# A change to a kernel

A Trainium2 kernel in Tile for eight cores. Each change is traced through the code before it is run; then its result is given, and at the end why.

## The inputs

From the reference program:

~~~python
D_MODEL = 1024
BATCH = 1
SEQ = 2048
DEPTH = 1
PLE_DIM = 256
GM_HEADS = 8
GM_HEAD_DIM = 64
GM_WIDTH = GM_HEADS * GM_HEAD_DIM
GM_CHUNK = 128
ML_HEADS = 4
ML_HEAD_DIM = 128
ML_WIDTH = ML_HEADS * ML_HEAD_DIM
ML_CHUNK = 128
QK_CONV = 4
FFN_CONV = 3
D_FF = 2816
D_MIX = GM_WIDTH + ML_WIDTH
IN_COLS = 2 * GM_WIDTH + 4 * ML_WIDTH + 2 * ML_HEADS
EPS = 1e-6
kernel_name = "hymba_style_gmlp_mlstm_hybrid"
_first_inputs = setup_float32
_narrow_inputs = setup_float32
~~~

The reference program's inputs, by name, type and shape, before any split over the cores:

~~~text
x: bfloat16 [1, 2048, 1024]
p: bfloat16 [1, 1, 2048, 256]
g_mix: bfloat16 [1, 1024]
w_in: bfloat16 [1, 1024, 3080]
gm_ln_g: bfloat16 [1, 512]
gm_ln_b: bfloat16 [1, 512]
gm_ws: bfloat16 [1, 8, 128, 128]
gm_bs: bfloat16 [1, 8, 128]
ml_conv_w: bfloat16 [1, 4, 1024]
ml_conv_b: bfloat16 [1, 1024]
ml_b_i: bfloat16 [1, 4]
ml_b_f: bfloat16 [1, 4]
ml_norm_g: bfloat16 [1, 512]
w_out: bfloat16 [1, 1024, 1024]
g_ffn: bfloat16 [1, 1024]
w_up: bfloat16 [1, 1024, 5632]
ffn_conv_w: bfloat16 [1, 3, 5632]
ffn_conv_b: bfloat16 [1, 5632]
w_down: bfloat16 [1, 2816, 1024]
g_ple: bfloat16 [1, 1024]
w_ple_gate: bfloat16 [1, 1024, 1024]
w_ple: bfloat16 [1, 256, 1024]
g_final: bfloat16 [1024]
~~~

## The kernel

This version passes the check below. Parts that the changes do not touch are left out, as marked.

~~~python
import math
import numpy as np
import concourse.bass as bass
from concourse import mybir
from concourse.libnrt import PhysicalAddress, get_dma_mask_from_physical, logical_to_physical_core_id
DT = mybir.dt
BF, F32, I32 = DT.bfloat16, DT.float32, DT.int32
AF = mybir.ActivationFunctionType
ALU = mybir.AluOpType
AX = mybir.AxisListType
EPS = 1e-6
T = 256
# ... lines 13 to 24 left out
def kernel(tc, ins, outs):
    nc = tc.nc
    table = nc.inline_tensor(_core_table(), name="core_table")
    with (
        tc.sbuf_pool(name="wring", bufs=1) as wp,
        tc.sbuf_pool(name="consts", bufs=1) as cp,
        tc.sbuf_pool(name="acts", bufs=1) as ap,
        tc.sbuf_pool(name="work", bufs=2) as kp,
        tc.psum_pool(name="ps", bufs=1) as pp,
    ):
        env = dict(tc=tc, nc=nc, ins=ins, outs=outs, table=table, wp=wp, cp=cp, ap=ap, kp=kp, pp=pp)
        _body(**env)
def _body(tc, nc, ins, outs, table, wp, cp, ap, kp, pp):
    V, S, G, PE = nc.vector, nc.scalar, nc.gpsimd, nc.tensor
    def mm_ps(shape, name):
# ... lines 40 to 45 stand in the diff
        y = kp.tile([128, n], I32, name=nm + "_y", tag="rs_y", bufs=2)
        xh = kp.tile([128, n], F32, name=nm + "_xh", tag="rs_xh", bufs=2)
        a = kp.tile([128, n], F32, name=nm + "_a", tag="rs_a", bufs=2)
        V.tensor_scalar(out=y[:], in0=x.bitcast(I32), scalar1=1, scalar2=None, op0=ALU.logical_shift_right)
        V.tensor_scalar(out=xh[:], in0=x, scalar1=-0.5, scalar2=None, op0=ALU.mult)
        V.tensor_scalar(out=y[:], in0=y[:], scalar1=-1.0, scalar2=float(0x5F3759DF), op0=ALU.mult, op1=ALU.add)
        yf = y[:].bitcast(F32)
        for it in range(2):
            if n == 1:
                V.scalar_tensor_tensor(out=a[:], in0=yf, scalar=xh[:], in1=yf, op0=ALU.mult, op1=ALU.mult)
            else:
                V.tensor_tensor(out=a[:], in0=yf, in1=yf, op=ALU.mult)
                V.tensor_tensor(out=a[:], in0=a[:], in1=xh[:], op=ALU.mult)
            V.scalar_tensor_tensor(out=out if it == 1 else yf, in0=a[:], scalar=1.5, in1=yf, op0=ALU.add, op1=ALU.mult)
    D = nc.sync.dma_start
    def bc_load(name, src, eng, tag=None):
        t = cp.tile([128, src.shape[-1]], BF, name=name, tag=tag or name)
        eng.dma_start(out=t[:], in_=src.partition_broadcast(128))
# ... lines 64 to 79 stand in the diff
    xf = ins["x"].rearrange("b s d -> (b s) d")
    for c in range(2):
        D(out=x[:, c, :], in_=xf[bass.ds(pid * T + 128 * c, 128), :])
    hrow = (pid * T + 2045) % 2048
    D(out=xh[0:3, :], in_=xf[bass.ds(hrow, 3), :])
    ctab = cp.tile([128, 32], F32, name="ctab")
    D(out=ctab[:], in_=table[bass.ds(pid, 1), :].rearrange("a b -> (a b)").partition_broadcast(128))
    def w_tile(name):
        return wp.tile([128, 4096], BF, name=name, tag="W", bufs=NW)
    def load_in(name, c0):
        t = w_tile(name)
        v = t[:].rearrange("p (k c) -> p k c", k=8)
# ... lines 92 to 97 stand in the diff
    wo = load_in("wo", 2560)
    wgv = load_in("wgv", 512)
    ws = cp.tile([128, 8, 128], BF, name="ws", tag="ws")
    D(out=ws[:], in_=ins["gm_ws"].rearrange("o h t s -> t (o h) s"))
    wu = load_in("wu", 0)
    lnb = bc_load("lnb", ins["gm_ln_b"][0], nc.sync)
    bsb = cp.tile([128, 4, 128], BF, name="bsb")
    bsv = ins["gm_bs"].rearrange("o (j i) t -> (o i) j t", i=2)
    for i in range(2):
        D(out=bsb[64 * i : 64 * i + 64, :, :], in_=bsv[i].partition_broadcast(64))
    idf = cp.tile([128, 128], F32, name="idf")
    G.memset(idf[:], 1.0)
    G.affine_select(out=idf[:], in_=idf[:], pattern=[[-1, 128]], compare_op=ALU.is_equal, fill=0.0, base=0, channel_multiplier=1)
    idb = cp.tile([128, 128], BF, name="idb")
    G.tensor_copy(idb[:], idf[:])
    cst = cp.tile([128, 2], F32, name="cst")
    LNS = math.log(128 ** -0.5)
    G.memset(cst[:, 0:1], LNS)
    ones4 = cp.tile([4, 256], F32, name="ones4")
    G.memset(ones4[:], 1.0)
    far = cp.tile([128, 128], BF, name="far")
    G.memset(far[:], 0.0)
    G.affine_select(out=far[:], in_=far[:], pattern=[[1, 128]], compare_op=ALU.is_ge, fill=1.0e30, base=0, channel_multiplier=-1)
    va = ap.tile([128, 2, 4, 129], BF, name="va")
    G.memset(va[:], 1.0)
    sel = cp.tile([68, 4, 128], BF, name="sel")
    split = cp.tile([68, 2, 256], BF, name="split")
    G.memset(sel[:], 0.0)
    for b in range(3):
        G.affine_select(out=sel[:], in_=sel[:], pattern=[[-1, 4], [0, 128]], compare_op=ALU.not_equal, fill=1.0, base=-32 * b, channel_multiplier=1)
    G.memset(split[:], 0.0)
    CW = 4 * 129
    ab_s = ap.tile([4, 2], F32, name="ab_s")
    ab_r = ap.tile([4, 8, 2], F32, name="ab_r")
    mine = ap.tile([128, CW], BF, name="mine")
    every = ap.tile([128, 8, CW], BF, name="every", tag="every")
    halo_s = ap.tile([128, 16], BF, name="halo_s")
    halo_r = ap.tile([128, 8, 16], BF, name="halo_r")
# ... lines 136 to 143 stand in the diff
        def sumsq(xin, ss, rows, n, nm):
            jk = kp.tile([128, 512], BF, name="%s_jk%d" % (nm, n), tag="jk", bufs=2)
            S.activation(jk[0:rows, :], xin[:, 512 * n : 512 * n + 512], AF.Square, accum_out=ss[0:rows, n : n + 1])
        def ss_tile(nm):
            return kp.tile([128, 2], F32, name=nm + "_ss", tag="ss", bufs=3)
        def inv_rms(ss, nm):
            v = kp.tile([128, 2], F32, name=nm + "_v", tag="nv", bufs=2)
            V.tensor_scalar(out=v[:, 0:1], in0=ss[:, 0:1], scalar1=1.0 / 1024, scalar2=EPS, op0=ALU.mult, op1=ALU.add)
            V.scalar_tensor_tensor(out=v[:, 1:2], in0=ss[:, 1:2], scalar=1.0 / 1024, in1=v[:, 0:1], op0=ALU.mult, op1=ALU.add)
            rs = kp.tile([128, 1], F32, name=nm + "_rs", tag="rs", bufs=3)
            rsqrt(rs[:], v[:, 1:2], 1, nm)
            return rs
        def norm_T(xin, rs, rows, gain, dst, nm):
            h = kp.tile([128, 1024], BF, name=nm + "_h", tag="h", bufs=2)
            for n in range(2):
                sl = slice(512 * n, 512 * n + 512)
                V.scalar_tensor_tensor(out=h[0:rows, sl], in0=xin[:, sl], scalar=rs[0:rows, :], in1=gain[0:rows, sl], op0=ALU.mult, op1=ALU.mult)
            for n in range(2):
                ps = tp_ps([128, 4, 128], BF, "%s_tp%d" % (nm, n))
# ... lines 163 to 174 stand in the diff
        for c in range(2):
            ss = ss_tile("n0%d" % c)
            for n in range(2):
                sumsq(x[:, c, :], ss, 128, n, "n0%d" % c)
            sss.append(ss)
        ssh = ss_tile("n0h")
# ... lines 181 to 199 stand in the diff
        gi, za, zm, lf, bt, at, mc = gt("gi"), gt("za"), gt("zm"), gt("lf"), gt("bt"), gt("at"), gt("mc")
        V.tensor_scalar(out=zm[:], in0=psg[0:4, 256:512], scalar1=bif32[:, 1:2], scalar2=0.0, op0=ALU.add, op1=ALU.min)
        V.tensor_scalar(out=za[:], in0=psg[0:4, 256:512], scalar1=bif32[:, 1:2], scalar2=0.0, op0=ALU.add, op1=ALU.max)
        V.tensor_tensor(out=za[:], in0=zm[:], in1=za[:], op=ALU.subtract)
        S.activation(za[:], za[:], AF.Exp)
        S.activation(za[:], za[:], AF.Ln, bias=1.0)
        V.tensor_scalar(out=gi[:], in0=psg[0:4, 0:256], scalar1=bif32[:, 0:1], scalar2=None, op0=ALU.add)
        V.tensor_tensor(out=lf[:], in0=zm[:], in1=za[:], op=ALU.subtract)
        V.tensor_tensor_scan(out=bt[:], data0=ones4[:], data1=lf[:], initial=0.0, op0=ALU.mult, op1=ALU.add)
        V.tensor_tensor(out=at[:], in0=gi[:], in1=bt[:], op=ALU.subtract)
        V.tensor_tensor_scan(out=mc[:], data0=at[:], data1=at[:], initial=-3.0e38, op0=ALU.max, op1=ALU.max)
        aw = gt("aw")
        V.tensor_scalar(out=aw[:], in0=at[:], scalar1=mc[:, 255:256], scalar2=None, op0=ALU.subtract)
        V.tensor_copy(ab_s[:, 0:1], mc[:, 255:256])
        V.tensor_copy(ab_s[:, 1:2], bt[:, 255:256])
        n_ab = send(ab_r[:], ab_s[:], s_ab)
        diag = ap.tile([128, 32, 128], BF, name="diag", tag="diag")
        for i in range(4):
            for j in range(4):
                n = 8 * j + 4 + i
                V.tensor_scalar(out=diag[:, n, :], in0=idb[:], scalar1=pcol[:, n : n + 1], scalar2=None, op0=ALU.mult)
        for i in range(4):
            for j in range(4):
                n = 8 * j + i
                G.tensor_scalar(out=diag[:, n, :], in0=idb[:], scalar1=pcol[:, n : n + 1], scalar2=None, op0=ALU.mult)
        G.memset(yr[0][:].rearrange("p a b -> p (a b)").bitcast(F32), 0.0)
        def proj(w, i, nm):
            ps = mm_ps([128, 512], nm)
            for k in range(8):
                PE.matmul(ps[:, 0:259], lhsT=w[:, k, 128 * i : 128 * i + 128], rhs=hT[:, k, :], start=(k == 0), stop=(k == 7))
            raw = kp.tile([128, 259], BF, name=nm + "_r", tag="raw", bufs=4)
            S.copy(raw[:], ps[:, 0:259])
            return raw
        def conv_mm(raw, blk, nm):
            ps = mm_ps([128, 512], nm + "_c")
            for j in range(4):
                PE.matmul(ps[:, 0:256], lhsT=diag[:, 8 * j + blk, :], rhs=raw[:, j : j + 256], start=(j == 0), stop=(j == 3))
            return ps
        def conv_act(ps, blk):
            S.activation(qkT[:, blk, :], ps[:, 0:256], AF.Silu, bias=pcol[:, 32 + blk : 33 + blk])
        def rows_mm(w, c, nm):
            ps = mm_ps([128, 512], "%s%d" % (nm, c))
            for k in range(8):
                PE.matmul(ps[:], lhsT=hT[:, k, 3 + 128 * c : 131 + 128 * c], rhs=w[:, k, :], start=(k == 0), stop=(k == 7))
            return ps
        def v_tile(c):
            ps = rows_mm(wv, c, "v")
            V.tensor_copy(va[:, c, :, 0:128], ps[:].rearrange("p (h e) -> p h e", h=4))
# ... lines 248 to 254 left out
        for i, src in enumerate((aw, at)):
# ... lines 256 to 269 left out
        for hp in range(2):
# ... lines 271 to 275 left out
        n_state = send(every[:], mine[:], s_state)
        V.tensor_scalar(out=tok[:].rearrange("p c h -> p (c h)"), in0=pst[:, 8:16], scalar1=LNS, scalar2=None, op0=ALU.add)
        cc.wait_inc(s_ab, n_ab, acquire=[ab_r[:]])
        sb = kp.tile([4, 8], F32, name="sb", bufs=1)
        V.tensor_tensor(out=sb[:], in0=ab_r[:, :, 1], in1=ctab[0:4, 0:8], op=ALU.mult)
        for j in range(6, -1, -1):
            V.tensor_tensor(out=sb[:, j : j + 1], in0=sb[:, j : j + 1], in1=sb[:, j + 1 : j + 2], op=ALU.add)
        L = kp.tile([4, 8], F32, name="L", bufs=1)
        V.tensor_tensor(out=L[:], in0=ab_r[:, :, 0], in1=sb[:], op=ALU.add)
        pneg = kp.tile([4, 8], F32, name="pneg", bufs=1)
        V.tensor_scalar(out=pneg[:], in0=ctab[0:4, 0:8], scalar1=-1.0, scalar2=1.0e30, op0=ALU.add, op1=ALU.mult)
        V.tensor_tensor(out=L[:], in0=L[:], in1=ctab[0:4, 0:8], op=ALU.mult)
        V.tensor_tensor(out=L[:], in0=L[:], in1=pneg[:], op=ALU.add)
        M0 = kp.tile([4, 1], F32, name="M0", bufs=1)
        V.tensor_reduce(out=M0[:], in_=L[:], op=ALU.max, axis=AX.X)
        V.tensor_tensor(out=M0[:], in0=M0[:], in1=sb[:, 0:1], op=ALU.max)
        V.tensor_scalar(out=L[:], in0=L[:], scalar1=M0[:], scalar2=None, op0=ALU.subtract)
        mt, iw, nf, rem = gt("mt"), gt("iw"), gt("nf"), gt("rem")
        mid = kp.tile([4, 256], BF, name="mid", bufs=1)
        V.tensor_scalar(out=mt[:], in0=mc[:], scalar1=M0[:], scalar2=None, op0=ALU.max)
        V.tensor_tensor(out=nf[:], in0=bt[:], in1=mt[:], op=ALU.add)
        V.tensor_copy(split[0:4, 0, :], mt[:])
        V.tensor_tensor(out=rem[:], in0=mt[:], in1=split[0:4, 0, :], op=ALU.subtract)
# ... lines 299 to 316 stand in the diff
        Wd = kp.tile([4, 4, 8], F32, name="Wd", bufs=1)
        V.tensor_tensor(out=Wd[:], in0=Wr[:].unsqueeze(1).to_broadcast([4, 4, 8]), in1=idf[0:4, 0:4].unsqueeze(2).to_broadcast([4, 4, 8]), op=ALU.mult)
        V.tensor_copy(split[0:4, 1, :], iw[:])
        V.tensor_tensor(out=split[32:36, 1, :], in0=iw[:], in1=split[0:4, 1, :], op=ALU.subtract)
        fl = kp.tile([128, 2, 4], F32, name="fl", bufs=1)
# ... lines 322 to 327 stand in the diff
            PE.matmul(pm[:, 0:128], lhsT=idb[:], rhs=far[:], start=False, stop=True)
            PE.matmul(pm[:, 256:384], lhsT=sel[:, i, :], rhs=split[:, 0, 128:256], start=True, stop=False)
            PE.matmul(pm[:, 256:384], lhsT=idb[:], rhs=far[:], start=False, stop=True)
            S.activation(E[:, i, 0:256], pm[:, 0:256], AF.Exp, scale=-1.0, bias=tok[:, 0, i : i + 1])
            S.activation(E[:, i, 256:384], pm[:, 256:384], AF.Exp, scale=-1.0, bias=tok[:, 1, i : i + 1])
        def scores(i):
            ps = mm_ps([128, 512], "sT%d" % i)
            PE.matmul(ps[:, 0:256], lhsT=kT[:, i, 0:128], rhs=qT[:, i, :], start=True, stop=True)
            PE.matmul(ps[:, 256:384], lhsT=kT[:, i, 128:256], rhs=qT[:, i, 128:256], start=True, stop=True)
            V.tensor_tensor(out=P[:, i, :], in0=ps[:, 0:384], in1=E[:, i, :], op=ALU.mult)
        def scaled_q(i):
# ... lines 339 to 384 stand in the diff
            t0 = w_tile("wout%d" % i)
            for h in range(2):
                G.tensor_copy(t0[0:1, 2048 * h : 2048 * h + 1], every[0:1, 0, 0:1])
            t = t0[:].rearrange("p (k c) -> p k c", k=4)
            D(out=t[:, 0:2, :], in_=w_out[:, 4 * i : 4 * i + 2, :])
            D(out=t[:, 2:4, :], in_=w_out[:, 4 * i + 2 : 4 * i + 4, :])
            wout.append(t)
        g_ffn = bc_load("g_ffn", ins["g_ffn"][0], nc.sync)
        frow = cp.tile([128, 2, 128], BF, name="frow")
        fcw = ins["ffn_conv_w"].rearrange("o j (i p) -> (o j i) p", p=128)
        D(out=frow[0:88, 0, :], in_=fcw[0:88, :])
        D(out=frow[0:44, 1, :], in_=fcw[88:132, :])
        D(out=frow[44:88, 1, :], in_=ins["ffn_conv_b"].rearrange("o (i p) -> (o i) p", p=128))
        pt = ap.tile([128, 2, 256], BF, name="pt")
        D(out=pt[:], in_=ins["p"].rearrange("o b (c p) d -> p (o b c) d", p=128))
        wple = cp.tile([128, 2, 1024], BF, name="wple")
# ... lines 401 to 430 stand in the diff
            for k in range(8):
# ... lines 432 to 486 stand in the diff
        for j in range(4):
            for i in range(2):
                PE.matmul(ps[64 * i : 64 * i + 64, j, :], lhsT=lnb[:, 128 * j + 64 * i : 128 * j + 64 * i + 64], rhs=wsT[:, 2 * j + i, :], start=True, stop=True)
        V.tensor_tensor(out=Bc[:], in0=ps[:], in1=bsb[:], op=ALU.add)
        for j in range(4):
            ps = mm_ps([128, 2, 128], "mx%d" % j)
            for c in range(2):
                for i in range(2):
                    PE.matmul(ps[64 * i : 64 * i + 64, c, :], lhsT=vh[:, c, 128 * j + 64 * i : 128 * j + 64 * i + 64], rhs=wsT[:, 2 * j + i, :], start=True, stop=True)
            m = kp.tile([128, 2, 128], F32, name="m%d" % j, tag="t1", bufs=8)
            V.scalar_tensor_tensor(out=m[:], in0=ps[:], scalar=pcol[:, 44 + j : 45 + j], in1=Bc[:, j, :].unsqueeze(1).to_broadcast([128, 2, 128]), op0=ALU.mult, op1=ALU.add)
            G.tensor_tensor(out=mixT[:, j, :], in0=m[:].rearrange("p c t -> p (c t)"), in1=uT[:, j, :], op=ALU.mult)
        ple = ap.tile([128, 2, 1024], BF, name="ple")
        pT = ap.tile([128, 2, 2, 128], BF, name="pT")
        ps = tp_ps([128, 4, 128], BF, "p_tp")
        for c in range(2):
            for k in range(2):
                PE.transpose(ps[:, 2 * c + k, :], pt[:, c, 128 * k : 128 * k + 128], idb[:])
        S.copy(pT[:].rearrange("p c k t -> p (c k) t"), ps[:])
        fcol = cp.tile([128, 4, 44], F32, name="fcol")
        for i in range(2):
            ps = tp_ps([128, 128], BF, "frow_tp%d" % i)
            PE.transpose(ps[:, 0:88], frow[0:88, i, :], idb[0:88, 0:88])
            S.copy(fcol[:, 2 * i : 2 * i + 2, :].rearrange("p a b -> p (a b)"), ps[:, 0:88])
        def ple_tile(c, n):
            ps = mm_ps([128, 512], "ple%d%d" % (c, n))
            for k in range(2):
                PE.matmul(ps[:], lhsT=pT[:, c, k, :], rhs=wple[:, k, 512 * n : 512 * n + 512], start=(k == 0), stop=(k == 1))
            S.activation(ple[:, c, 512 * n : 512 * n + 512], ps[:], AF.Copy, scale=0.5)
        ple_tile(0, 0)
        ple_tile(0, 1)
        n1ss = {}
        def out_proj(c):
            n1ss[c] = ss_tile("n1%d" % c)
            for n in range(2):
                ps = mm_ps([128, 512], "wo%d%d" % (c, n))
                for k in range(8):
# ... lines 524 to 550 stand in the diff
        hs = kp.tile([128, 16], F32, name="hs", bufs=1)
        V.tensor_reduce(out=hs[:], in_=ht[:], op=ALU.add, axis=AX.X)
        V.tensor_copy(h2T[:, :, 0:2], hs[:].rearrange("p (k t) -> p k t", k=8))
        aTs = [ap.tile([128, n, 256], BF, name="aT%d" % j, tag=tg) for j, (n, tg) in enumerate(((6, "E"), (6, "P"), (8, "qkT"), (2, "uT")))]
        aT = [t[:, j, :] for t in aTs for j in range(t.shape[1])]
        for i in range(22):
            cv = []
            for s in range(2):
# ... lines 559 to 562 left out
                else:
                    ps = mm_ps([128, 512], "up%d_%d" % (i, s))
                    up(i, s, ps, 0, 258)
                t = kp.tile([128, 256], F32, name="fc%d_%d" % (i, s), tag="t1", bufs=8)
                S.activation(t[:], ps[:, 2:258], AF.Identity, bias=fcol[:, 3, ci : ci + 1], scale=fcol[:, 2, ci : ci + 1])
                for j in (1, 0):
                    V.scalar_tensor_tensor(out=t[:], in0=ps[:, j : j + 256], scalar=fcol[:, j, ci : ci + 1], in1=t[:], op0=ALU.mult, op1=ALU.add)
                cv.append(t)
            sa = kp.tile([128, 256], F32, name="sa%d" % i, tag="t1", bufs=8)
            S.activation(sa[:], cv[0][:], AF.Silu)
            G.tensor_tensor(out=aT[i], in0=sa[:], in1=cv[1][:], op=ALU.mult)
# ... lines 574 to 606 stand in the diff
            return ss
        def final(c, ss):
# ... lines 609 to 615 stand in the diff
        with in_order():
            down(0, 0, s20)
            down(0, 1, s20)
            rs = inv_rms(s20, "n20")
            down(1, 0, s21)
# ... lines 621 to 628 stand in the diff
~~~

## The check

Each version is built for the chip and then run in the instruction-level simulator with its race detector on. The run must end, and the outputs must be finite and agree with the reference within bounds. A version can fail by a data race, a semaphore race, a deadlock, NaN or inf, wrong values, a read of memory that it has not written, or a refusal by the build. The simulator fills memory that was never written with NaN and refuses most reads of bytes that still belong to an earlier tile. Tile gives a tile its slot at its first write; tiles of one tag take their slots in the order in which the code first writes them, while other ready work may be reordered; a deadlock over slots is found when the kernel is built.

## Change 1, to the kernel above

~~~diff
--- before.py
+++ after.py
@@ -40,6 +40,10 @@
         return pp.tile(shape, F32, name=name, tag="mm", bufs=6)
     def in_order():
         return tc.manual_schedule(engines={mybir.EngineType.PE})
+    def warm(n, nm):
+        ps = pp.tile([128, 512], F32, name=nm, tag="tp", bufs=2)
+        for _ in range(n):
+            PE.matmul(ps[:], lhsT=hot[:, 0:128], rhs=hot[:], start=True, stop=True)
     def tp_ps(shape, dtype, name):
         return pp.tile(shape, dtype, name=name, tag="tp", bufs=2)
     def rsqrt(out, x, n, nm):
@@ -64,16 +68,10 @@
         return t
     w_in = ins["w_in"].rearrange("o (k p) c -> p (o k) c", p=128)
     prow = cp.tile([128, 128], BF, name="prow")
-    g_mix = bc_load("g_mix", ins["g_mix"][0], S)
-    S.dma_start(out=prow[0:32, :], in_=ins["ml_conv_w"].rearrange("o j (i p) -> (o j i) p", p=128))
-    S.dma_start(out=prow[32:40, :], in_=ins["ml_conv_b"].rearrange("o (i p) -> (o i) p", p=128))
-    S.dma_start(out=prow[40:44, :], in_=ins["ml_norm_g"].rearrange("o (i p) -> (o i) p", p=128))
-    S.dma_start(out=prow[44:48, :], in_=ins["gm_ln_g"].rearrange("o (i p) -> (o i) p", p=128))
-    wgate = cp.tile([128, 8, 8], BF, name="wgate")
-    S.dma_start(out=wgate[:], in_=w_in[:, :, 3072:3080])
-    bif = cp.tile([4, 2], BF, name="bif")
-    S.dma_start(out=bif[:, 0:1], in_=ins["ml_b_i"].rearrange("o h -> h o"))
-    S.dma_start(out=bif[:, 1:2], in_=ins["ml_b_f"].rearrange("o h -> h o"))
+    hot = cp.tile([128, 512], BF, name="hot")
+    V.memset(hot[:], 0.0)
+    jk0 = kp.tile([128, 512], BF, name="jk0", tag="jk", bufs=2)
+    S.activation(jk0[:, 0:1], hot[:, 0:1], AF.Square)
     x = ap.tile([128, 2, 1024], BF, name="x")
     xh = ap.tile([128, 1024], BF, name="xh", tag="uT")
     pid = nc.sync.partition_id()
@@ -92,6 +90,16 @@
         D(out=v[:, 0:4, :], in_=w_in[:, 0:4, c0 : c0 + 512])
         D(out=v[:, 4:8, :], in_=w_in[:, 4:8, c0 : c0 + 512])
         return v
+    D(out=prow[0:32, :], in_=ins["ml_conv_w"].rearrange("o j (i p) -> (o j i) p", p=128))
+    D(out=prow[32:40, :], in_=ins["ml_conv_b"].rearrange("o (i p) -> (o i) p", p=128))
+    D(out=prow[40:44, :], in_=ins["ml_norm_g"].rearrange("o (i p) -> (o i) p", p=128))
+    D(out=prow[44:48, :], in_=ins["gm_ln_g"].rearrange("o (i p) -> (o i) p", p=128))
+    D(out=prow[48:56, :], in_=ins["g_mix"].rearrange("o (i p) -> (o i) p", p=128))
+    wgate = cp.tile([128, 8, 8], BF, name="wgate")
+    D(out=wgate[:], in_=w_in[:, :, 3072:3080])
+    bif = cp.tile([4, 2], BF, name="bif")
+    D(out=bif[:, 0:1], in_=ins["ml_b_i"].rearrange("o h -> h o"))
+    D(out=bif[:, 1:2], in_=ins["ml_b_f"].rearrange("o h -> h o"))
     wk = load_in("wk", 1536)
     wv = load_in("wv", 2048)
     wq = load_in("wq", 1024)
@@ -136,8 +144,8 @@
     yr = [ap.tile([128, 8, 1024], BF, name="yr%d" % c) for c in range(2)]
     grp = [list(range(8))]
     shared = [ab_r[:], every[:], halo_r[:], yr[0][:], yr[1][:]]
-    with tc.collective(replica_groups=grp, shared_outs=shared, sems=5) as cc:
-        s_ab, s_state, s_halo, s_y0, s_y1 = cc.sems
+    with tc.collective(replica_groups=grp, shared_outs=shared, sems=7) as cc:
+        s_ab, s_state, s_halo, *s_y = cc.sems
         def send(dst, src, sem):
             return cc.remote_dma_broadcast_einops(dst, src, remote_sem=sem, repeat="R p f -> S p R f")
         hT = ap.tile([128, 8, 259], BF, name="hT", tag="hT")
@@ -163,12 +171,19 @@
                 for k in range(4):
                     o = 512 * n + 128 * k
                     PE.transpose(ps[:, k, 0:rows], h[0:rows, o : o + 128], idb[0:rows, 0:rows])
-                if rows < 128:
-                    V.tensor_scalar(out=dst[:, 4 * n : 4 * n + 4, :], in0=ps[:, :, 0:rows], scalar1=ctab[:, 16:17], scalar2=None, op0=ALU.mult)
-                elif n == 0:
+                if n == 0:
                     V.tensor_copy(dst[:, 0:4, :], ps[:])
                 else:
                     S.copy(dst[:, 4:8, :], ps[:])
+        def norm0_T(xin, rs, rows, gcol, dst, nm):
+            h = kp.tile([128, 1024], BF, name=nm + "_h", tag="h", bufs=2)
+            V.tensor_scalar(out=h[0:rows, :], in0=xin, scalar1=rs[0:rows, :], scalar2=None, op0=ALU.mult)
+            for n in range(2):
+                ps = tp_ps([128, 4, 128], BF, "%s_tp%d" % (nm, n))
+                for k in range(4):
+                    o = 512 * n + 128 * k
+                    PE.transpose(ps[:, k, 0:rows], h[0:rows, o : o + 128], idb[0:rows, 0:rows])
+                V.tensor_tensor(out=dst[:, 4 * n : 4 * n + 4, :], in0=ps[:, :, 0:rows], in1=gcol[:, 4 * n : 4 * n + 4].unsqueeze(2).to_broadcast([128, 4, rows]), op=ALU.mult)
         order = tc.manual_schedule(engines={mybir.EngineType.PE, mybir.EngineType.Activation})
         order.__enter__()
         sss = []
@@ -181,19 +196,22 @@
         V.memset(ssh[:], 1.0)
         for n in range(2):
             sumsq(xh[0:3, :], ssh, 3, n, "n0h")
-        pcol = cp.tile([128, 48], F32, name="pcol")
+        pcol = cp.tile([128, 56], F32, name="pcol")
+        warm(8, "warm0")
         ps = tp_ps([128, 128], BF, "prow_tp")
-        PE.transpose(ps[:, 0:48], prow[0:48, :], idb[0:48, 0:48])
+        PE.transpose(ps[:, 0:56], prow[0:56, :], idb[0:56, 0:56])
+        V.tensor_copy(pcol[:], ps[:, 0:56])
+        ghalo = cp.tile([128, 8], F32, name="ghalo")
+        V.tensor_scalar(out=ghalo[:], in0=pcol[:, 48:56], scalar1=ctab[:, 16:17], scalar2=None, op0=ALU.mult)
         for c in range(2):
             rs = inv_rms(sss[c], "n0%d" % c)
-            norm_T(x[:, c, :], rs, 128, g_mix, hT[:, :, 3 + 128 * c : 131 + 128 * c], "n0%d" % c)
-        V.tensor_copy(pcol[:], ps[:, 0:48])
+            norm0_T(x[:, c, :], rs, 128, pcol[:, 48:56], hT[:, :, 3 + 128 * c : 131 + 128 * c], "n0%d" % c)
         psg = mm_ps([128, 512], "psg")
         for j in (1, 0):
             for k in range(8):
                 PE.matmul(psg[0:4, 256 * j : 256 * j + 256], lhsT=wgate[:, k, 4 * j : 4 * j + 4], rhs=hT[:, k, 3:259], start=(k == 0), stop=(k == 7))
         rs = inv_rms(ssh, "n0h")
-        norm_T(xh[0:3, :], rs, 3, g_mix, hT[:, :, 0:3], "n0h")
+        norm0_T(xh[0:3, :], rs, 3, ghalo, hT[:, :, 0:3], "n0h")
         bif32 = cp.tile([4, 2], F32, name="bif32")
         V.tensor_copy(bif32[:], bif[:])
         gt = lambda n: kp.tile([4, 256], F32, name=n, tag="t1", bufs=8)
@@ -299,18 +317,19 @@
         V.tensor_copy(mid[:], rem[:])
         V.tensor_copy(split[32:36, 0, :], rem[:])
         V.tensor_tensor(out=split[64:68, 0, :], in0=rem[:], in1=mid[:], op=ALU.subtract)
-        oth = ap.tile([128, 2, 512], BF, name="oth")
-        def o_tile(c):
-            ps = rows_mm(wo, c, "o")
-            S.activation(oth[:, c, :], ps[:], AF.Tanh, scale=0.5)
+        G.affine_select(out=ws[:], in_=ws[:], pattern=[[0, 8], [-1, 128]], compare_op=ALU.is_ge, fill=0.0, base=0, channel_multiplier=1)
         conv_act(conv_mm(raws[0], 0, "q0"), 0)
         raws.append(proj(wq, 2, "q2"))
         conv_act(conv_mm(raws[1], 1, "q1"), 1)
         raws.append(proj(wq, 3, "q3"))
         conv_act(conv_mm(raws[2], 2, "q2"), 2)
-        o_tile(0)
+        wsT = cp.tile([128, 8, 128], BF, name="wsT")
+        for n in range(2):
+            ps = tp_ps([128, 4, 128], BF, "ws_tp%d" % n)
+            for i in range(4):
+                PE.transpose(ps[:, i, :], ws[:, 4 * n + i, :], idb[:])
+            V.tensor_copy(wsT[:, 4 * n : 4 * n + 4, :], ps[:])
         conv_act(conv_mm(raws[3], 3, "q3"), 3)
-        o_tile(1)
         Wr = kp.tile([4, 8], F32, name="Wr", bufs=1)
         S.activation(Wr[:], L[:], AF.Exp)
         S.activation(iw[:], mt[:], AF.Exp, scale=-1.0, bias=M0[:])
@@ -322,6 +341,7 @@
         E = ap.tile([128, 4, 384], BF, name="E")
         P = ap.tile([128, 4, 384], BF, name="P")
         qs = ap.tile([128, 4, 256], BF, name="qs")
+        oth = ap.tile([128, 2, 512], BF, name="oth")
         def decay(i):
             pm = mm_ps([128, 512], "mt%d" % i)
             PE.matmul(pm[:, 0:256], lhsT=sel[:, i, :], rhs=split[:, 0, :], start=True, stop=False)
@@ -339,46 +359,39 @@
             pq = mm_ps([128, 512], "iw%d" % i)
             PE.matmul(pq[:, 0:256], lhsT=sel[:, i, :], rhs=split[:, 1, :], start=True, stop=True)
             V.tensor_tensor(out=qs[:, i, :], in0=pq[:, 0:256], in1=qT[:, i, :], op=ALU.mult)
-        for i in range(4):
-            decay(i)
-        gv_ps = [rows_mm(wgv, 0, "gv")]
+        decay(0)
+        decay(1)
+        ps_o = rows_mm(wo, 0, "o")
         psx = tp_ps([128, 512], F32, "w_b")
         PE.matmul(psx[:, 0:32], lhsT=ones4[:, 0:128], rhs=Wd[:].rearrange("p h j -> p (h j)"), start=True, stop=True)
         for c in range(2):
             PE.transpose(psx[:, 32 + 4 * c : 36 + 4 * c], nf[:, 128 * c : 128 * c + 128], idf[0:4, 0:4])
         Wb = kp.tile([128, 4, 8], F32, name="Wb", bufs=1)
         V.tensor_copy(Wb[:].rearrange("p h j -> p (h j)"), psx[:, 0:32])
+        decay(2)
+        decay(3)
         S.activation(fl[:].rearrange("p c h -> p (c h)"), psx[:, 32:40], AF.Exp, scale=-1.0)
-        for i in range(4):
-            scores(i)
-            scaled_q(i)
+        S.activation(oth[:, 0, :], ps_o[:], AF.Tanh, scale=0.5)
         cc.wait_inc(s_state, n_state, acquire=[every[:]])
         scl = ap.tile([128, 4, 7, 129], BF, name="scl", tag="diag")
         for i in range(4):
             for j in range(7):
-                eng = G if j == 6 else V
+                eng = G if j >= 5 else V
                 eng.tensor_scalar(out=scl[:, i, j, :], in0=every[:, j, 129 * i : 129 * i + 129], scalar1=Wb[:, i, j : j + 1], scalar2=None, op0=ALU.mult)
-        G.affine_select(out=ws[:], in_=ws[:], pattern=[[0, 8], [-1, 128]], compare_op=ALU.is_ge, fill=0.0, base=0, channel_multiplier=1)
+        ps_o = rows_mm(wo, 1, "o")
+        S.activation(oth[:, 1, :], ps_o[:], AF.Tanh, scale=0.5)
+        gv_ps = [rows_mm(wgv, 0, "gv")]
+        for i in range(4):
+            scores(i)
+            scaled_q(i)
         gv_ps.append(rows_mm(wgv, 1, "gv"))
-        G.memset(yr[1][:].rearrange("p a b -> p (a b)").bitcast(F32), 0.0)
-        wsT = cp.tile([128, 8, 128], BF, name="wsT")
-        for n in range(2):
-            ps = tp_ps([128, 4, 128], BF, "ws_tp%d" % n)
-            for i in range(4):
-                PE.transpose(ps[:, i, :], ws[:, 4 * n + i, :], idb[:])
-            V.tensor_copy(wsT[:, 4 * n : 4 * n + 4, :], ps[:])
-        vh = ap.tile([128, 2, 512], BF, name="vh")
-        for c in range(2):
-            g = kp.tile([128, 512], F32, name="g%d" % c, tag="t2", bufs=4)
-            S.activation(g[:], gv_ps[c][:], AF.Gelu)
-            st = kp.tile([128, 6], F32, name="bst%d" % c, tag="bst", bufs=2)
-            V.bn_stats(st[:], g[:])
-            mv = kp.tile([128, 2], F32, name="bmv%d" % c, tag="bmv", bufs=2)
-            V.bn_aggr(mv[:], st[:])
-            V.tensor_scalar(out=mv[:, 1:2], in0=mv[:, 1:2], scalar1=EPS, scalar2=None, op0=ALU.add)
-            rs = kp.tile([128, 1], F32, name="lnr%d" % c, tag="rs", bufs=3)
-            rsqrt(rs[:], mv[:, 1:2], 1, "ln%d" % c)
-            V.tensor_scalar(out=vh[:, c, :], in0=g[:], scalar1=mv[:, 0:1], scalar2=rs[:], op0=ALU.subtract, op1=ALU.mult)
+        C0 = ap.tile([128, 4, 129], BF, name="C0")
+        for hp in range(2):
+            ps = mm_ps([128, 2, 129], "c0%d" % hp)
+            for i in range(2):
+                for j in range(7):
+                    PE.matmul(ps[:, i, :], lhsT=idb[:], rhs=scl[:, 2 * hp + i, j, :], start=(j == 0), stop=(j == 6))
+            V.tensor_copy(C0[:, 2 * hp : 2 * hp + 2, :], ps[:])
         w_out = ins["w_out"].rearrange("o (k p) c -> p (o k) c", p=128)
         wout = []
         for i in range(2):
@@ -401,30 +414,24 @@
         D(out=wple[:], in_=ins["w_ple"].rearrange("o (k p) c -> p (o k) c", p=128))
         w_up = ins["w_up"].rearrange("o (k p) c -> p (o k) c", p=128)
         wup = []
-        for i in range(11):
+        def load_up(i, after=None):
             t = w_tile("wup%d" % i)[:].rearrange("p (k s c) -> p k s c", k=8, s=2)
             for s in range(2):
+                if after is not None:
+                    V.tensor_copy(t[0:1, 0, s, 0:1], after)
                 c0 = 2816 * s + 256 * i
                 D(out=t[:, :, s, :], in_=w_up[:, :, c0 : c0 + 256])
             wup.append(t)
-            if i == 5:
-                g_ple = bc_load("g_ple", ins["g_ple"][0], nc.sync, "g_mix")
-                g_fin = bc_load("g_fin", ins["g_final"][:], nc.sync, "ws")
-        w_dn = ins["w_down"].rearrange("o (k p) c -> p (o k) c", p=128)
-        wdn = []
-        for i in range(6):
-            n = min(4, 22 - 4 * i)
-            t = w_tile("wdn%d" % i)[:].rearrange("p (k c) -> p k c", k=4)
-            for h in range(n // 2):
-                D(out=t[:, 2 * h : 2 * h + 2, :], in_=w_dn[:, 4 * i + 2 * h : 4 * i + 2 * h + 2, :])
-            wdn.append(t)
-        w_pg = ins["w_ple_gate"].rearrange("o (k p) c -> p (o k) c", p=128)
-        wpg = []
-        for i in range(2):
-            t = w_tile("wpg%d" % i)[:].rearrange("p (k c) -> p k c", k=4)
-            D(out=t[:, 0:2, :], in_=w_pg[:, 4 * i : 4 * i + 2, :])
-            D(out=t[:, 2:4, :], in_=w_pg[:, 4 * i + 2 : 4 * i + 4, :])
-            wpg.append(t)
+        for i in range(5):
+            load_up(i)
+        g_ple = bc_load("g_ple", ins["g_ple"][0], nc.sync)
+        g_fin = bc_load("g_fin", ins["g_final"][:], nc.sync, "ws")
+        vh = ap.tile([128, 2, 512], BF, name="vh")
+        gs = []
+        for c in range(2):
+            g = kp.tile([128, 512], F32, name="g%d" % c, tag="t2", bufs=4)
+            S.activation(g[:], gv_ps[c][:], AF.Gelu)
+            gs.append(g)
         uT = ap.tile([128, 4, 256], BF, name="uT", tag="uT")
         def u_tile(j):
             ps = mm_ps([128, 512], "u%d" % j)
@@ -432,55 +439,54 @@
                 PE.matmul(ps[:, 0:256], lhsT=wu[:, k, 128 * j : 128 * j + 128], rhs=hT[:, k, 3:259], start=(k == 0), stop=(k == 7))
             S.activation(uT[:, j, :], ps[:, 0:256], AF.Gelu)
         u_tile(0)
-        u_tile(1)
-        C0 = ap.tile([128, 4, 129], BF, name="C0")
-        for hp in range(2):
-            ps = mm_ps([128, 2, 129], "c0%d" % hp)
-            for i in range(2):
-                for j in range(7):
-                    PE.matmul(ps[:, i, :], lhsT=idb[:], rhs=scl[:, 2 * hp + i, j, :], start=(j == 0), stop=(j == 6))
-            V.tensor_copy(C0[:, 2 * hp : 2 * hp + 2, :], ps[:])
         x1 = ap.tile([128, 2, 1024], F32, name="x1", tag="diag")
         h2T = ap.tile([128, 8, 258], BF, name="h2T", tag="hT")
         mixT = ap.tile([128, 8, 256], BF, name="mixT")
-        def head_out(c):
-            z = kp.tile([128, 4, 128], F32, name="z%d" % c, tag="t2", bufs=4)
-            dn = kp.tile([128, 4], F32, name="dn%d" % c, tag="dn", bufs=2)
-            dm = kp.tile([128, 4], F32, name="dm%d" % c, tag="dm", bufs=2)
-            zs = kp.tile([128, 4], F32, name="zs%d" % c, tag="zs", bufs=2)
-            zj = kp.tile([128, 128], BF, name="zj%d" % c, tag="zj", bufs=2)
+        z = kp.tile([128, 2, 4, 128], F32, name="z", tag="z", bufs=1)
+        zj = kp.tile([128, 128], BF, name="zj", tag="zj", bufs=2)
+        dn = kp.tile([128, 2, 4], F32, name="dn", bufs=1)
+        dm = kp.tile([128, 2, 4], F32, name="dm", bufs=1)
+        zs = kp.tile([128, 8], F32, name="zs", bufs=1)
+        zr = kp.tile([128, 8], F32, name="zr", bufs=1)
+        for c in (1, 0):
             for hp in range(2):
                 ps = mm_ps([128, 2, 129], "nm%d%d" % (c, hp))
-                with in_order():
-                    for i in range(2):
-                        hh = 2 * hp + i
-                        if c == 0:
-                            PE.matmul(ps[:, i, :], lhsT=P[:, hh, 0:128], rhs=va[:, 0, hh, :], start=True, stop=False)
-                        else:
-                            PE.matmul(ps[:, i, :], lhsT=P[:, hh, 128:256], rhs=va[:, 0, hh, :], start=True, stop=False)
-                            PE.matmul(ps[:, i, :], lhsT=P[:, hh, 256:384], rhs=va[:, 1, hh, :], start=False, stop=False)
-                        PE.matmul(ps[:, i, :], lhsT=qs[:, hh, 128 * c : 128 * c + 128], rhs=C0[:, hh, :], start=False, stop=True)
-                V.scalar_tensor_tensor(out=z[:, 2 * hp : 2 * hp + 2, :], in0=oth[:, c, 256 * hp : 256 * hp + 256].rearrange("p (h e) -> p h e", h=2), scalar=1.0, in1=ps[:, :, 0:128], op0=ALU.add, op1=ALU.mult)
                 for i in range(2):
-                    S.activation(zj[:], z[:, 2 * hp + i, :], AF.Square, accum_out=zs[:, 2 * hp + i : 2 * hp + i + 1])
-                V.tensor_copy(dn[:, 2 * hp : 2 * hp + 2], ps[:, :, 128])
-            V.scalar_tensor_tensor(out=dm[:], in0=dn[:], scalar=-1.0, in1=dn[:], op0=ALU.mult, op1=ALU.max)
-            V.tensor_tensor(out=dm[:], in0=dm[:], in1=fl[:, c, :], op=ALU.max)
-            V.scalar_tensor_tensor(out=dm[:], in0=dm[:], scalar=4.0 * EPS, in1=dm[:], op0=ALU.mult, op1=ALU.mult)
-            V.scalar_tensor_tensor(out=zs[:], in0=zs[:], scalar=1.0 / 128, in1=dm[:], op0=ALU.mult, op1=ALU.add)
-            zr = kp.tile([128, 4], F32, name="zr%d" % c, tag="zr", bufs=2)
-            rsqrt(zr[:], zs[:], 4, "zr%d" % c)
-            hn = kp.tile([128, 4, 128], BF, name="hn%d" % c, tag="hn", bufs=2)
-            V.tensor_tensor(out=hn[:], in0=z[:], in1=zr[:].unsqueeze(2).to_broadcast([128, 4, 128]), op=ALU.mult)
-            return hn
-        def head_T(c, hn):
+                    hh = 2 * hp + i
+                    if c == 0:
+                        PE.matmul(ps[:, i, :], lhsT=P[:, hh, 0:128], rhs=va[:, 0, hh, :], start=True, stop=False)
+                    else:
+                        PE.matmul(ps[:, i, :], lhsT=P[:, hh, 128:256], rhs=va[:, 0, hh, :], start=True, stop=False)
+                        PE.matmul(ps[:, i, :], lhsT=P[:, hh, 256:384], rhs=va[:, 1, hh, :], start=False, stop=False)
+                    PE.matmul(ps[:, i, :], lhsT=qs[:, hh, 128 * c : 128 * c + 128], rhs=C0[:, hh, :], start=False, stop=True)
+                V.scalar_tensor_tensor(out=z[:, c, 2 * hp : 2 * hp + 2, :], in0=oth[:, c, 256 * hp : 256 * hp + 256].rearrange("p (h e) -> p h e", h=2), scalar=1.0, in1=ps[:, :, 0:128], op0=ALU.add, op1=ALU.mult)
+                V.tensor_copy(dn[:, c, 2 * hp : 2 * hp + 2], ps[:, :, 128])
+                for i in range(2):
+                    S.activation(zj[:], z[:, c, 2 * hp + i, :], AF.Square, accum_out=zs[:, 4 * c + 2 * hp + i : 4 * c + 2 * hp + i + 1])
+        V.scalar_tensor_tensor(out=dm[:], in0=dn[:], scalar=-1.0, in1=dn[:], op0=ALU.mult, op1=ALU.max)
+        V.tensor_tensor(out=dm[:], in0=dm[:], in1=fl[:], op=ALU.max)
+        V.scalar_tensor_tensor(out=dm[:], in0=dm[:], scalar=4.0 * EPS, in1=dm[:], op0=ALU.mult, op1=ALU.mult)
+        V.scalar_tensor_tensor(out=zs[:], in0=zs[:], scalar=1.0 / 128, in1=dm[:].rearrange("p c h -> p (c h)"), op0=ALU.mult, op1=ALU.add)
+        rsqrt(zr[:], zs[:], 8, "zr")
+        hn = kp.tile([128, 2, 4, 128], BF, name="hn", tag="hn", bufs=1)
+        for c in (1, 0):
+            V.tensor_tensor(out=hn[:, c], in0=z[:, c], in1=zr[:, 4 * c : 4 * c + 4].unsqueeze(2).to_broadcast([128, 4, 128]), op=ALU.mult)
+        def head_T(c):
             ps = tp_ps([128, 4, 128], BF, "hn_tp%d" % c)
             for i in range(4):
-                PE.transpose(ps[:, i, :], hn[:, i, :], idb[:])
+                PE.transpose(ps[:, i, :], hn[:, c, i, :], idb[:])
             V.tensor_tensor(out=mixT[:, 4:8, 128 * c : 128 * c + 128], in0=ps[:], in1=pcol[:, 40:44].unsqueeze(2).to_broadcast([128, 4, 128]), op=ALU.mult)
-        hn1 = head_out(1)
+        for c in range(2):
+            st = kp.tile([128, 6], F32, name="bst%d" % c, tag="bst", bufs=2)
+            V.bn_stats(st[:], gs[c][:])
+            mv = kp.tile([128, 2], F32, name="bmv%d" % c, tag="bmv", bufs=2)
+            V.bn_aggr(mv[:], st[:])
+            V.tensor_scalar(out=mv[:, 1:2], in0=mv[:, 1:2], scalar1=EPS, scalar2=None, op0=ALU.add)
+            rs = kp.tile([128, 1], F32, name="lnr%d" % c, tag="rs", bufs=3)
+            rsqrt(rs[:], mv[:, 1:2], 1, "ln%d" % c)
+            V.tensor_scalar(out=vh[:, c, :], in0=gs[c][:], scalar1=mv[:, 0:1], scalar2=rs[:], op0=ALU.subtract, op1=ALU.mult)
+        u_tile(1)
         u_tile(2)
-        hn0 = head_out(0)
         u_tile(3)
         Bc = cp.tile([128, 4, 128], F32, name="Bc")
         ps = mm_ps([128, 4, 128], "Bc_ps")
@@ -524,27 +530,44 @@
                     PE.matmul(ps[:], lhsT=mixT[:, k, 128 * c : 128 * c + 128], rhs=wout[k // 4][:, k % 4, 512 * n : 512 * n + 512], start=(k == 0), stop=(k == 7))
                 V.tensor_tensor(out=x1[:, c, 512 * n : 512 * n + 512], in0=ps[:], in1=x[:, c, 512 * n : 512 * n + 512], op=ALU.add)
                 sumsq(x1[:, c, :], n1ss[c], 128, n, "n1%d" % c)
-        head_T(1, hn1)
+        head_T(1)
         out_proj(1)
         rs = inv_rms(n1ss[1], "n11")
-        head_T(0, hn0)
+        head_T(0)
         out_proj(0)
         norm_T(x1[:, 1, :], rs, 128, g_ffn, h2T[:, :, 130:258], "n11")
         V.tensor_copy(halo_s[:].rearrange("p (k t) -> p k t", k=8), h2T[:, :, 256:258])
         n_halo = send(halo_r[:], halo_s[:], s_halo)
         cc.wait_inc(s_halo, n_halo, acquire=[halo_r[:]])
+        for i in range(5, 11):
+            load_up(i, halo_s[0:1, 0:1] if i < 7 else None)
+        w_dn = ins["w_down"].rearrange("o (k p) c -> p (o k) c", p=128)
+        wdn = []
+        for i in range(6):
+            n = min(4, 22 - 4 * i)
+            t = w_tile("wdn%d" % i)[:].rearrange("p (k c) -> p k c", k=4)
+            for h in range(n // 2):
+                D(out=t[:, 2 * h : 2 * h + 2, :], in_=w_dn[:, 4 * i + 2 * h : 4 * i + 2 * h + 2, :])
+            wdn.append(t)
+        w_pg = ins["w_ple_gate"].rearrange("o (k p) c -> p (o k) c", p=128)
+        wpg = []
+        for i in range(2):
+            t = w_tile("wpg%d" % i)[:].rearrange("p (k c) -> p k c", k=4)
+            D(out=t[:, 0:2, :], in_=w_pg[:, 4 * i : 4 * i + 2, :])
+            D(out=t[:, 2:4, :], in_=w_pg[:, 4 * i + 2 : 4 * i + 4, :])
+            wpg.append(t)
         def up(i, s, ps, lo, hi):
             for k in range(8):
                 PE.matmul(ps[:, lo:hi], lhsT=wup[i // 2][:, k, s, 128 * (i % 2) : 128 * (i % 2) + 128], rhs=h2T[:, k, lo:hi], start=(k == 0), stop=(k == 7))
         early = {}
         rs = inv_rms(n1ss[0], "n10")
-        for i in range(2):
+        ple_tile(1, 0)
+        ple_tile(1, 1)
+        for i in range(3):
             for s in range(2):
                 early[i, s] = mm_ps([128, 512], "up%d_%d" % (i, s))
                 up(i, s, early[i, s], 130, 258)
         norm_T(x1[:, 0, :], rs, 128, g_ffn, h2T[:, :, 2:130], "n10")
-        ple_tile(1, 0)
-        ple_tile(1, 1)
         order.__exit__(None, None, None)
         ht = kp.tile([128, 16, 8], F32, name="ht", bufs=1)
         V.tensor_tensor(out=ht[:], in0=halo_r[:].rearrange("p j f -> p f j"), in1=ctab[:, 8:16].unsqueeze(1).to_broadcast([128, 16, 8]), op=ALU.mult)
@@ -574,33 +597,40 @@
         ys = ap.tile([128, 2, 1024], BF, name="ys", tag="every")
         h3T = ap.tile([128, 2, 8, 128], BF, name="h3T", tag="mixT")
         ov = outs[0].rearrange("b (r c p) d -> p c (b r) d", c=2, p=128)
-        def to_rank0(dst, src, sem):
+        def to_rank0(dst, src, sems):
             for arm in tc.SwitchCoreId([mybir.EngineType.Pool]):
                 base = arm.logical - arm.logical % 8
                 phys = [logical_to_physical_core_id(base + q, arm.node_id_4) for q in range(8)]
                 rank = arm.logical % 8
                 if rank == 0:
-                    n = sum(get_dma_mask_from_physical(phys[q], phys[0]).bit_count() for q in range(1, 8))
-                    cc.wait_inc(sem, n, acquire=[dst[:]])
+                    for sem, lo, hi in ((sems[0], 1, 4), (sems[1], 4, 8)):
+                        n = sum(get_dma_mask_from_physical(phys[q], phys[0]).bit_count() for q in range(lo, hi))
+                        cc.wait_inc(sem, n, acquire=[dst[:, lo:hi, :]])
                 else:
                     to = PhysicalAddress.from_phys(phys[0])
                     mask = get_dma_mask_from_physical(phys[rank], phys[0])
-                    cc.remote_dma(dst[:, rank, :], src, remote_sem=sem, pid=to.pnc, routing_id=to.rid, dma_engine_mask=mask)
+                    cc.remote_dma(dst[:, rank, :], src, remote_sem=sems[rank // 4], pid=to.pnc, routing_id=to.rid, dma_engine_mask=mask)
         def down(c, n, ss):
             ps = mm_ps([128, 512], "dn%d%d" % (c, n))
             for k in range(22):
                 PE.matmul(ps[:], lhsT=aT[k][:, 128 * c : 128 * c + 128], rhs=wdn[k // 4][:, k % 4, 512 * n : 512 * n + 512], start=(k == 0), stop=(k == 21))
             V.tensor_tensor(out=x1[:, c, 512 * n : 512 * n + 512], in0=ps[:], in1=x1[:, c, 512 * n : 512 * n + 512], op=ALU.add)
             sumsq(x1[:, c, :], ss, 128, n, "n2%d" % c)
-        def gate(c):
-            ss = ss_tile("fin%d" % c)
+        def gate_mm(c):
+            out = []
             for n in range(2):
                 sl = slice(512 * n, 512 * n + 512)
                 ps = mm_ps([128, 512], "gt%d%d" % (c, n))
                 for k in range(8):
                     PE.matmul(ps[:], lhsT=h3T[:, c, k, :], rhs=wpg[k // 4][:, k % 4, sl], start=(k == 0), stop=(k == 7))
+                out.append(ps)
+            return out
+        def gate(c, pss):
+            ss = ss_tile("fin%d" % c)
+            for n in range(2):
+                sl = slice(512 * n, 512 * n + 512)
                 th = kp.tile([128, 512], F32, name="th%d%d" % (c, n), tag="t2", bufs=4)
-                S.activation(th[:], ps[:], AF.Tanh, scale=0.5)
+                S.activation(th[:], pss[n][:], AF.Tanh, scale=0.5)
                 V.scalar_tensor_tensor(out=th[:], in0=th[:], scalar=1.0, in1=ple[:, c, sl], op0=ALU.add, op1=ALU.mult)
                 V.tensor_tensor(out=x1[:, c, sl], in0=x1[:, c, sl], in1=th[:], op=ALU.add)
                 sumsq(x1[:, c, :], ss, 128, n, "fin%d" % c)
@@ -609,7 +639,7 @@
             rs = inv_rms(ss, "fin%d" % c)
             V.scalar_tensor_tensor(out=ys[:, c, :], in0=x1[:, c, :], scalar=rs[:], in1=g_fin[:], op0=ALU.mult, op1=ALU.mult)
             D(out=ov[:, c, 0:1, :], in_=ys[:, c : c + 1, :])
-            to_rank0(yr[c], ys[:, c, :], (s_y0, s_y1)[c])
+            to_rank0(yr[c], ys[:, c, :], s_y[2 * c : 2 * c + 2])
             D(out=ov[:, c, 1:4, :], in_=yr[c][:, 1:4, :])
             D(out=ov[:, c, 4:8, :], in_=yr[c][:, 4:8, :])
         s20, s21 = ss_tile("n20"), ss_tile("n21")
@@ -621,8 +651,11 @@
             norm_T(x1[:, 0, :], rs, 128, g_ple, h3T[:, 0], "n20")
             down(1, 1, s21)
             rs = inv_rms(s21, "n21")
-            ss0 = gate(0)
+            g0 = gate_mm(0)
+            warm(14, "warm1")
             norm_T(x1[:, 1, :], rs, 128, g_ple, h3T[:, 1], "n21")
-            ss1 = gate(1)
+            ss0 = gate(0, g0)
+            g1 = gate_mm(1)
+            ss1 = gate(1, g1)
         final(0, ss0)
         final(1, ss1)
~~~

### Trace

1. The diff, hunk by hunk.
- `warm(n, nm)`: matmuls of `hot` into a "tp" PSUM tile that nobody reads.
- The `g_mix` broadcast goes; `hot` and `jk0` come.
- `prow`, `wgate` and `bif` loads move to the sync queue; `prow[48:56]` takes `g_mix`.
- The collective goes from 5 to 7 semaphores.
- `norm_T` loses its `rows < 128` arm; `norm0_T` is new.
- `pcol` grows to 56 columns; `ghalo` is new.
- `ws` masking and `wsT` move earlier; `o_tile` becomes two inline pieces.
- `scl` gives j = 5 and 6 to GpSimd; `C0` moves up; `G.memset(yr[1]...)` is deleted.
- `load_up` loads 0..4 early and 5..10 after the halo send; `wdn` and `wpg` follow.
- Head output becomes one `z` for both chunks, with an 8-wide rsqrt.
- `early` goes from 2 to 3 blocks; `to_rank0` uses two semaphores per chunk; `gate` splits.

2. `hot` is written whole by `V.memset(hot[:], 0.0)` before any `warm`. The output [128, 512] F32 is 2048 bytes, one bank, and each matmul has `start=True`. `jk0[:, 0:1]` is one column, written and never read. Nothing unwritten is read here.

3. Is `prow[0:56, :]` complete before its transpose? Rows 0:32, 32:40, 40:44, 44:48 and 48:56 are each loaded; 1024/128 gives 8 rows for `g_mix`. The identity is `idb[0:56, 0:56]`. `pcol[:, 48:56]` then holds gain block k in column k, and `gcol[:, 4 * n : 4 * n + 4]` takes blocks 0..3 and 4..7, which match `o = 512 * n + 128 * k`. The multiply by gain after the transpose is the same product.

4. Halo rows: `ghalo` is `pcol[:, 48:56]` times `ctab[:, 16:17]`, the factor that the removed arm applied. With rows = 3, `h[0:3, :]` is written and transposed, and `ps[:, k, 0:3]` is read. One PSUM input and one SBUF input on VectorE is legal, since the Trainium skill's PSUM page forbids only two PSUM tensor inputs. The remaining `norm_T` calls all have 128 rows.

5. PSUM slots, "mm" of 6. `decay(0)`, `decay(1)`, `ps_o`, `decay(2)`, `decay(3)` hold at most five before the Exps and the Tanh free them, and the Activation order is the code order: the Exps, `fl`, then Tanh. Then the second `ps_o`, freed by its Tanh, then `gv_ps[0]`, scores and scaled_q in turn, `gv_ps[1]`, and two `c0` tiles; VectorE frees the short ones. No cycle appears.

6. `early` with range(3) holds 3 x 2 = 6 slots, the whole tag. Both `ple_tile(1, n)` calls now come before it and are freed by their Copy. After it, `norm_T` "n10" takes "tp" only, so `h2T[:, :, 2:130]` can be completed and the up loop can free block 0. Blocks 0..2 use `wup[0]` and `wup[1]`, loaded early. The branch that uses `early` is left out (lines 559 to 562), so its condition is not judged.

7. The head block: c = 1 then 0, each hp writes `z[:, c, 2hp:2hp+2]`, `dn[:, c, 2hp:2hp+2]` and `zs` columns 4c + 2hp + i, hence 4..7 then 0..3. All eight are written before `rsqrt(zr[:], zs[:], 8, "zr")`. `dm` flattened as (c h) has the same order, and `fl` is [128, 2, 4]. `zr[:, 4 * c : 4 * c + 4]` matches. `C0` needs j = 0..6 of `scl`, all written by the two engines.

8. `ws`: the mask is now issued before the `wsT` transposes, and `g_fin` takes the tag "ws" after these in code order. The `load_up` gating copies read `halo_s[0:1, 0:1]`, written before. In the W ring, all tiles are first written in code order: `wout`, `wup` 0..4, `wup` 5..10, `wdn`, `wpg`. The early ones wait for input weights whose last readers need no later weight. NW is left out. No cycle is seen.

9. Semaphores: `s_ab, s_state, s_halo, *s_y` gives s_y four entries. Chunk 0 uses 0 and 1, chunk 1 uses 2 and 3. Ranks 1..3 use `sems[0]` and ranks 4..7 `sems[1]` by `rank // 4`; the waits sum masks over (1, 4) and (4, 8). Counts and senders agree, with no semaphore shared between groups.

10. The deleted memset: who writes `yr[1]` now? Before, `G.memset(yr[1][:]...)` zeroed all of it. `G.memset(yr[0][:]...)` remains for chunk 0. No added line writes `yr[1]`, and the left-out lines are untouched by the change. What remains is `cc.remote_dma(dst[:, rank, :], src, ... pid=to.pnc ...)`, which writes rank 0's memory, and the wait in the arm `if rank == 0`.

Then every core runs, outside the arms, `D(out=ov[:, c, 1:4, :], in_=yr[c][:, 1:4, :])` and the 4:8 line. On rank 0, slots 1..7 have arrived by then. On ranks 1..7 nothing sends to the core and no wait is taken, so for c = 1 the DMA reads bytes of `yr[1]` that nothing wrote there.

11. Could those bytes hold something finite? `yr1` has its own name as tag in a bufs=1 pool, so no earlier tile fills that slot. The simulator's fill is NaN, and the DMA copies it into the core's own `outs[0]`, rows of chunk 1, ranks 1..7. For c = 0 the zeros from the remaining memset are copied instead. The builder need not object, since the rank 0 arm's `acquire=[dst[:, lo:hi, :]]` names those bytes as produced.

12. `gate_mm` and `gate`: two "mm" tiles for g0 are held across `warm(14, "warm1")` and the "n21" transposes, which use "tp"; the Tanh reads free them. Space grows by about 1 KiB for `hot` and 4 KiB for `z`; the total cannot be formed because NW is left out.

13. Weighing: the missing write of `yr[1]` on cores 1..7 is certain on every schedule, since no instruction there writes it. It should show as NaN in the outputs of those cores; a report of the unwritten read itself is the near alternative. A check that looked only at rank 0 would miss it. The unseen `early` branch and the space are lesser risks. The forecast is NaN.

Verdict before the run: it produces NaN or inf (chance of passing: 12 in 100).

### Result

The version read memory that it had not written, or went out of bounds.

~~~text
concourse.bass_interp.WorkerFailure: Worker process crashed during simulation: 2 (exit code 1), 3 (exit code 1), 4 (exit code 1), 5 (exit code 1), 6 (exit code 1), 7 (exit code 1), 8 (exit code 1)
Worker 2 raised RuntimeError: Attempt to read data for sbuf tensor yr1_194 (id: 38) accessed memory that's uninitialized
(The other workers' errors are in this exception's `raised`, and on stderr.)
~~~

## Trying a fix

Step 10 found this fault. Tensor `yr1_194` is `yr[1]`; the seven failed workers, 2 to 8, fit the seven ranks outside the `rank == 0` arm. The repair must supply the deleted zeroing, placed beside that of `yr[0]`, before the halo send.

~~~diff
--- before.py
+++ after.py
@@ -241,5 +241,6 @@
                 n = 8 * j + i
                 G.tensor_scalar(out=diag[:, n, :], in0=idb[:], scalar1=pcol[:, n : n + 1], scalar2=None, op0=ALU.mult)
-        G.memset(yr[0][:].rearrange("p a b -> p (a b)").bitcast(F32), 0.0)
+        for c in range(2):
+            G.memset(yr[c][:].rearrange("p a b -> p (a b)").bitcast(F32), 0.0)
         def proj(w, i, nm):
             ps = mm_ps([128, 512], nm)
~~~

Both `yr` tiles are then written whole on every core, so both output DMAs read defined bytes, and the space stays the same. The new risk is the order of rank 0's zeroing against the peers' writes into `yr[1]`; it should rest on the same halo exchange that already covers `yr[0]`. A second fault hidden so far, in the split semaphores or in the unseen `early` branch, remains possible but less likely than a pass. Chance of passing: 77 in 100.

The patched version passed the check.

The run confirms that the missing zeroing was the only fault the check had left to report; the patched version was not run on a chip. The patch cures the fault. It gives up one part of the change, the memset saved on GpSimd. The zeroing could perhaps also go back to its former place, after `gv_ps.append(rows_mm(wgv, 1, "gv"))`; no run shown tried that in the changed version. The order against the peers' writes passed, but no run tested it alone.

## Why change 1 failed

The message gives the deciding rule for this case: a DMA's read of never-written SBUF memory, here of `yr[1]`, is refused. Before the change, the deleted memset met it for c = 1. The `cc.wait_inc` calls cannot replace it: one declares a count and writes nothing, so a padded count orders the DMA without its data existing.

On a chip the copy would carry whatever those SBUF bytes held into those cores' own outputs. The restored zeros define these rows without giving those cores results.

The trace in hindsight. Step 10 decided the case by finding that nothing writes `yr[1]` on ranks 1 to 7; the outcome that the trace named was not the one that came.

Step 10: "no wait is taken" is false as far as it concerns the DMA: the join pads the other arms to rank 0's count, so the DMA after it waits, still without data.

Step 11: "the DMA copies it into the core's own `outs[0]`" is false: the simulator refused the read, so no NaN was copied.

Step 13: "It should show as NaN in the outputs" is false: the error was the uninitialized read that the step listed as "the near alternative".

Step 11's remark that "The builder need not object" was a guess; the build did pass. Doubts about space, `NW` and the unseen `early` branch (steps 6, 8, 12) are settled for the check by the patched version.

To carry over. When a change deletes a memset of a receive buffer that only one core receives into, check which cores later read the buffer, inside or outside the per-core arms, and who writes those bytes on each of them.
